# A change to a kernel

A Trainium2 kernel in raw Bass. Each change is traced through the code before it is run; then its result is given, and at the end why.

## The inputs

From the reference program:

~~~python
D_MODEL = 1024
BATCH = 1
SEQ = 256
DEPTH = 2
CTX_LEN = 256
GRID_W = 64
F_GROUPS = 4
F_GROUP_DIM = D_MODEL // 16
F_WIDTH = F_GROUPS * F_GROUP_DIM
G_HEADS = 4
G_HEAD_DIM = D_MODEL // 16
G_WIDTH = G_HEADS * G_HEAD_DIM
CHUNK = 128
A_HEADS = 8
A_NOPE = D_MODEL // 16
A_ROPE = D_MODEL // 32
A_V = D_MODEL // 16
A_QK = A_NOPE + A_ROPE
A_WIDTH = A_HEADS * A_V
Q_LORA = D_MODEL // 4
KV_LORA = D_MODEL // 8
MIX_WIDTH = F_WIDTH + G_WIDTH + A_WIDTH
IN_WIDTH = 2 * F_WIDTH + 3 * G_WIDTH + Q_LORA + KV_LORA + A_ROPE + A_WIDTH
ROPE_BASE = 10000.0
EPS = 1e-6
Q_BLOCK = 128
DEPTH_2 = 1
HEAD_DIM = 64
N_HEADS = 8
DILATED_GROUPS = ((128, 1), (512, 4), (2048, 16))
N_GROUPS = len(DILATED_GROUPS)
ATTN_WIDTH = N_HEADS * HEAD_DIM
CONV_CHANNELS = 512
CONV_WIDTH = 31
D_FF = -(-8 * D_MODEL // (3 * 256)) * 256
ROPE_THETA = 10000.0
BLOCK = 128
LN_EPS = 1e-5
QKV_COLS = N_GROUPS * 3 * ATTN_WIDTH
IN_COLS = QKV_COLS + 2 * CONV_CHANNELS + 2 * D_MODEL
def setup_inputs(seed=0):
    out = dict(first_inputs(seed))
    for name, value in second_inputs(seed + 1).items():
        if name != "x":
            out[name + "_2"] = value
    return out
def setup_inputs(seed=0):
    import zlib
    import numpy as np
    out = dict(_drawn_inputs(seed))
    spreads = {}
    factors = {'ctx': 5.461,
     'b_mod': 5.493,
     'norm_g': 7.166,
     'g_ln_g': 8.0,
     'g_bs': 8.0,
     'q_a_g': 8.0,
     'w_uq': 2.822,
     'kv_a_g': 8.0,
     'q_norm_g': 8.0,
     'k_norm_g': 8.0,
     'conv_b_2': 200.0,
     'conv_ln_g_2': 130.523,
     'conv_ln_b_2': 200.0,
     'ln1_b_2': 2.76,
     'ln2_b_2': 2.884,
     'conv_w_2': 4.691,
     'w_conv_out_2': 3.876}
    for name, (base, spread) in spreads.items():
        noise = np.random.default_rng([zlib.crc32(name.encode()), seed]).standard_normal(out[name].shape)
        drawn = base * np.exp(spread * noise) if base else spread * noise
        out[name] = __import__('jax').numpy.asarray(drawn.astype(out[name].dtype))
    for name, factor in factors.items():
        out[name] = (out[name] * factor).astype(out[name].dtype)
    return out
~~~

## The kernel

This version passes the check below. Parts that the changes do not touch are left out, as marked.

~~~python
import math
from contextlib import ExitStack
import numpy as np
import concourse.bass as bass
from concourse import mybir
F32 = mybir.dt.float32
F32R = mybir.dt.float32r
I32 = mybir.dt.int32
ALU = mybir.AluOpType
ACT = mybir.ActivationFunctionType
AX = mybir.AxisListType
P = 128
D = 1024
T = 256
TT = 512
KD = D // P
# ... lines 17 to 19 left out
LN_EPS = 1e-5
ALPHA = 2.0 ** 0.25
# ... lines 22 to 58 left out
class Sig:
    def __init__(self, sem, step=1):
        self.sem, self.step, self.n, self.at, self.counting = sem, step, 0, {}, True
    def up(self, key=None):
        self.n += self.step
        if key is not None and self.counting:
            self.at[key] = self.n
        return self.sem, self.step
# ... lines 67 to 69 left out
    def now(self):
        return self.sem, self.n
    def __getitem__(self, key):
        return self.sem, (self.at.get(key, 0) if self.counting else self.at[key])
class Eng:
    def __init__(self, e):
        self.e, self.seen = e, {}
    def wait_ge(self, *points):
        top = {}
        for p in points:
            if p is not None:
                top[p[0].name] = max(top.get(p[0].name, p), p, key=lambda x: x[1])
        for name, (sem, v) in top.items():
            if v > self.seen.get(name, 0):
                self.seen[name] = v
                self.e.wait_ge(sem, v)
class Psum:
    def __init__(self, ps):
        self.ps, self.bank, self.freed = ps, {}, {}
# ... lines 89 to 91 left out
    def take(self, key, n=1, hold=False, at=None):
        free = [i for i in (range(9 - n) if at is None else (at,)) if not any(j in self.held for j in range(i, i + n))]
        if not free:
            raise RuntimeError("no PSUM bank is free")
        i = min(free, key=lambda i: (max(self.age[i:i + n]), i))
        self.clock += 1
        self.bank[key] = i
        out = []
        for j in range(i, i + n):
            if self.holder[j] is not None:
                out += self.freed.get(self.holder[j], [])
            self.holder[j], self.age[j] = key, self.clock
            if hold:
                self.held.add(j)
        return out
    def drop(self, key, n=1):
# ... lines 108 to 111 left out
    def give(self, key, *points):
        self.freed[key] = points
    def ap(self, key, n=512, at=0, parts=slice(0, P)):
        b = self.bank.get(key, 0)
        return self.ps[parts, b * 512 + at:b * 512 + at + n]
class Weights:
    def __init__(self, K):
        self.K, self.plan, self.splits, self.rank, self.of, self.given, self.given_raw = K, [], [], [], {}, {}, {}
# ... lines 120 to 122 left out
    def take(self, key, desc, n, split):
        c = self.pos
        self.pos += 1
        if c == len(self.plan):
            self.plan.append((desc, n, split))
            self.rank.append(len(self.splits))
            self.of[key] = c
            if split:
                self.splits.append(c)
        return c
# ... lines 133 to 135 left out
    def hi(self, c):
        s = self.rank[c] % NHL
        return self.K.whi[:, s * CH:s * CH + self.plan[c][1]]
    def lo(self, c):
# ... lines 140 to 152 left out
def geometry(K):
    G = []
    for l in range(2):
# ... lines 156 to 178 left out
        g.V = area(4 * 512).rearrange("p (t n) -> p t n", t=4)
# ... lines 180 to 182 left out
        g.K = area(8 * TT).rearrange("p (h n) -> p h n", h=8)
# ... lines 184 to 195 left out
        G.append(g)
# ... lines 197 to 205 left out
    g.rot = g.P2
# ... lines 207 to 212 left out
    G.append(g)
    return G
XC = slice(256, 512)
# ... lines 216 to 228 left out
    for nm, m, a, b in places:
# ... lines 230 to 232 left out
BESIDE = (halves(*(("agate", m, 2 * m, 2 * m + 1) for m in range(4)), ("ggate", 0, 9, 11), ("gu", 0, 13, 15), ("ggate", 1, 17, 19), ("gu", 1, 21, 23), ("gws", 0, 25, 25)),
          halves(*(("agate", m, 2 * m, 2 * m + 1) for m in range(4)), ("gu", 1, 9, 11), ("gws", 0, 12, 12)))
def fills(i):
    return FILL[i:i + 1] if i < 16 else FILL[16 + (0, 2, 3, 5)[i - 16]:16 + (2, 3, 5, 6)[i - 16]]
def taps_of(n, m):
# ... lines 238 to 244 stand in the diff
        if not split:
            pe.wait_ge(W.landed(c))
            return c, W.raw(c), None
        pe.wait_ge(LO[W.rank[c]])
        return c, W.hi(c), W.lo(c)
    def lin(key, wname, l, cols, kk, xh, xl, N, xw, at=None):
        free = ps.take(key, at=at)
        c, wh, wl = weights(key, (wname, l, tuple(kk), cols), len(kk) * P)
        o = ps.ap(key, N)
        pe.wait_ge(*free)
        for j, k in enumerate(kk):
# ... lines 256 to 263 left out
        W.given[c] = M.now()
    def lin_first(key, wname, l, cols, n, xh, xl, N, xw):
        free = ps.take(key, hold=True)
        c, wh, wl = weights(key, (wname, l, tuple(range(KD)), cols), KD * P)
        o = ps.ap(key, N)
        pe.wait_ge(*free)
# ... lines 270 to 276 left out
    def lin_rest(begun, xh, xl, N, xw):
        key, c, wh, wl, n = begun
# ... lines 279 to 286 left out
        W.given[c] = M.now()
        ps.drop(key)
    def lin_wide(key, wname, cols, xw):
        free = ps.take(key)
        c, wh, wl = weights(key, (wname, 0, tuple(range(KD)), cols), KD * P)
        pe.wait_ge(*free)
# ... lines 293 to 298 left out
        W.given[c] = M.now()
    def lin_many(specs, xw):
        got = []
        for key, wname, l, cols, xh, xl, N in specs:
            free = ps.take(key)
            got.append((weights(key, (wname, l, tuple(range(KD)), cols), KD * P), free))
        for k in range(KD):
            b = slice(k * P, (k + 1) * P)
            pe.wait_ge(xw(k))
            for (key, wname, l, cols, xh, xl, N), ((c, wh, wl), free) in zip(specs, got):
                o = ps.ap(key, N)
                pe.wait_ge(*free)
# ... lines 311 to 317 left out
    def lin_tm(key, wname, l, cols, n, xh, xl, tiles, per, xw, side=None, mid=None):
        free = []
        for t in tiles:
            free += ps.take((*key, t))
        for g in range(0, KD, per):
            kk = range(g, min(g + per, KD))
            c, wh, wl = weights((*key, "w", g // per), (wname, l, tuple(kk), cols), len(kk) * n)
            pe.wait_ge(*free)
# ... lines 326 to 344 left out
    def mod_g(l, n, g):
        key = ("mod", l, n)
        if g == 0:
            pe.wait_ge(*ps.take(key, hold=True))
# ... lines 349 to 368 left out
    def mod_t(l, n):
        key = ("modT", l, n)
        pe.wait_ge(A["row", l, n], *ps.take(key))
# ... lines 372 to 374 left out
    def token_sums(key, nt):
        pe.wait_ge(V[(*key, "acc")], *ps.take((*key, "s")))
# ... lines 377 to 379 left out
    def spread(key, n):
        pe.wait_ge(V[(*key, "dg")], *ps.take((*key, "b"), hold=True))
        e.matmul(ps.ap((*key, "b"), n), C("ones"), K.rs[:, 0:n], start=True, stop=True, skip_group_check=True).then_inc(*M.up((*key, "b")))
    def keep(n):
        pe.wait_ge(V["zero"], *ps.take("keep"))
# ... lines 385 to 400 left out
    def first(i, a):
        nm, m = FIRST[i]
        key = (0, nm, m)
        free = ps.take(key, hold=True) if a == 0 else ()
# ... lines 405 to 407 left out
        pe.wait_ge(*free)
# ... lines 409 to 415 left out
        W.given[c] = M.now()
# ... lines 417 to 429 left out
    def layer(l):
# ... lines 431 to 435 left out
        def spec(nm, m, full=False):
            return (l, nm, m), "w_in", l, (OFF[nm] + P * m, P), XH if full else xh, XL if full else xl, TT if full else N
        def inp(nm, m, full=False):
# ... lines 439 to 500 left out
        def spatial():
            c, ws, _ = weights((l, "gws"), ("g_ws", l, (0, 1, 2, 3), (0, 128)), 512, split=False)
            pe.wait_ge(V[l, "gvn"])
            for m in range(2):
                pe.wait_ge(*ps.take((l, "sp", m)))
# ... lines 506 to 512 left out
        def fourier():
            c, wf, _ = weights((l, "fmix"), ("w_fmix", l, (0, 1), (0, 256)), 512, split=False)
            pe.wait_ge(K.c1["cst"])
            for i, nm in enumerate(("c64", "s64")):
                pe.wait_ge(*ps.take((l, "w12", i)))
# ... lines 518 to 524 left out
            for t in tiles:
                pe.wait_ge(*ps.take((l, "vf", t)))
# ... lines 527 to 533 left out
            for m in range(2):
                pe.wait_ge(*ps.take((l, "dft", m)))
# ... lines 536 to 569 left out
        def scores(i):
# ... lines 571 to 573 left out
            pe.wait_ge(*K.heads_done(l, "q", t // 2, t % 2), *K.heads_done(l, "k", 0), *(K.heads_done(l, "k", 1) if t >= 2 else []), *ps.take(key))
            e.matmul(ps.ap(key, n), g.Q[0:96, t % 2, h, :], g.K[0:96, h, 0:n], start=True, stop=True, skip_group_check=True).then_inc(*M.up(key))
        def turned(i):
            nk = 2 if items[i][0] < 2 else 4
            key = (l, "pT", i)
            pe.wait_ge(V[l, "p", i], *ps.take(key))
# ... lines 580 to 583 left out
        def values(i):
# ... lines 585 to 587 left out
            if h == 0:
                pe.wait_ge(*ps.take(key, hold=True))
# ... lines 590 to 635 left out
        if l == 0:
# ... lines 637 to 639 left out
            pe.wait_ge(V["h", 1, "acc"], *ps.take(key))
            for j in range(4):
                e.matmul(ps.ap(key, 1, j), K.acc[:, j * P:(j + 1) * P], C("ones", 0, 1), start=j == 0, stop=False, skip_group_check=True).then_inc(*M.up("acc1"))
            pe.wait_ge(A["xsq", 1, KD - 1])
            for j in range(4):
                i = e.matmul(ps.ap(key, 1, j), K.sq[:, 512 + j * P:512 + (j + 1) * P], C("ones", 0, 1), start=False, stop=j == 3, skip_group_check=True)
# ... lines 646 to 654 left out
    g = K.G[2]
# ... lines 656 to 658 left out
    for m in range(4):
        lin(("cb", m), "w_in_2", 0, (4608 + 512 + P * m, P), range(KD), x2h, x2l, 256, xt)
        lin(("ca", m), "w_in_2", 0, (4608 + P * m, P), range(KD), x2h, x2l, 256, xt)
    late = []
    def heads2():
# ... lines 664 to 670 stand in the diff
    for gi in range(3):
        for w in range(3):
            lin_tm(("qkv", gi, w), "w_in_2", 0, (gi * 1536 + w * 512, 512), 512, x2h, x2l, [0, 1], 2, xt)
            if late:
                heads2()
            if w < 2:
                late.append((gi, w))
# ... lines 678 to 681 left out
    def scores2(i):
        qb, h = ITEMS2[i]
        w = (qb + 1) * P
        pe.wait_ge(A["heads2"], *(x for y in range(2) for x in ps.take(("s2", i + y), 1 + qb, at=2 * y if qb else None)))
        for gi in range(3):
            for y in range(2):
                r = slice(64 * y, 64 * y + 64)
                n = e.matmul(ps.ap(("s2", i + y), w, gi * w), g.Q2[r, gi, h // 2, qb * P:(qb + 1) * P], g.K2[r, gi, h // 2, 0:w], start=True, stop=True, skip_group_check=True)
        n.then_inc(*M.up(("s2", i)))
    def turned2(i):
        qb = ITEMS2[i][0]
        n = 3 * (qb + 1)
        key = ("p2T", i)
        pe.wait_ge(V["p2", i], *ps.take(key, 1 + qb, at=4 if qb else None))
# ... lines 696 to 699 left out
    def values2(i):
        qb, h = ITEMS2[i]
        nb = qb + 1
        key = ("o2", qb)
        if h == 0:
            pe.wait_ge(*ps.take(key, hold=True, at=7 - qb))
# ... lines 706 to 715 left out
    def conv_sums():
        pe.wait_ge(V["cn", "acc"], *ps.take(("cn", "m")))
        e.matmul(ps.ap(("cn", "m"), 256), C("ones"), K.acc[:, 0:256], start=True, stop=True, skip_group_check=True).then_inc(*M.up(("cn", "m")))
    for i in range(20):
# ... lines 720 to 727 left out
        if i == 8:
            token_sums(("cn2",), 2)
        if i == 9:
            spread(("cn2",), 256)
            ps.drop(("cn2", "b"))
        for what, m in fills(i):
            (gate if what == "gate" else conv_out)(m, None if i < 8 or i > 15 else 6 if i < 13 else 7)
    M.mark("attn2")
    for what, m in FILL[22:]:
        conv_out(m)
    for m in range(0, KD, 2):
        c, wh, wl = weights(("ao", m), ("w_attn_out_2", 0, (0, 1, 2, 3), (P * m, 2 * P)), 1024)
        for y in range(2):
            pe.wait_ge(V["o2"], *ps.take(("ao", m + y)))
            o = ps.ap(("ao", m + y), 256)
            for k in range(4):
                b = slice(256 * k + P * y, 256 * k + P * y + P)
                e.matmul(o, wh[:, b], K.oh[:, k, :], start=k == 0, stop=False, skip_group_check=True)
                e.matmul(o, wh[:, b], K.ol[:, k, :], start=False, stop=False, skip_group_check=True)
# ... lines 747 to 763 stand in the diff
        if 0 in ts:
            down_w[f] = weights(("fd", f), ("w_ffn_down_2", 0, (f,), (0, D)), D)
        c, wh, wl = down_w[f]
        pe.wait_ge(V["f", f])
        for t in ts:
            if f == 0:
                pe.wait_ge(*ps.take(("fd", t), 2, hold=True))
# ... lines 771 to 775 left out
        if 1 in ts:
            W.given[c] = M.now()
    down_w = {}
    for f in range(KF):
# ... lines 780 to 785 left out
        if f < 4:
            t, q = f // 2, f % 2
            pe.wait_ge(A["x3", 4 * q + 3], *ps.take(("x3t", f)))
            for j in range(4):
                i = e.transpose(ps.ap(("x3t", f), P, j * P), K.XT[:, 4 * q + j, 256 + t * P:384 + t * P], C("ident"))
            i.then_inc(*M.up(("x3t", f)))
        if 3 <= f < LAST + 3:
            down(f - 3, (0, 1))
    for t in range(2):
# ... lines 795 to 801 stand in the diff
        for j, i in W.ahead(key, n):
            if j < done[0]:
                continue
            done[0] = j + 1
            ac.wait_ge(W.landed(i), W.given.get(W.splits[j - NHL]) if j >= NHL else None)
            e.activation(W.hi(i), W.raw(i), ACT.Copy).then_inc(*HI.up(j))
    def row(l, n, prev):
        ac.wait_ge(M["mod", l, n], M[("modT", *prev)] if prev else None)
        e.activation(K.modrow[0:96, :], ps.ap(("mod", l, n), 512, parts=slice(0, 96)), ACT.Copy).then_inc(*A.up(("row", l, n)))
        ps.give(("mod", l, n), A.now())
    def square(key, src, z, n, *after):
        ac.wait_ge(*after)
        e.activation(K.sq[:, z * 512:z * 512 + n], src, ACT.Square).then_inc(*A.up(key))
    def make_h(l, k):
        for s in range(2):
# ... lines 817 to 819 left out
            e.activation(hh[:, k, c], K.sq[:, z * 256:(z + 1) * 256], ACT.Identity, bias=K.modcol(l, 0, k, s)).then_inc(*A.up(("hh", l, k, s)))
    ac.wait_ge(K.c0["cst"], V["c32z"])
    e.activation(K.c32.rearrange("p (k n) -> p k n", n=32)[:, :, 0:2], C("cvec").rearrange("p (k n) -> p k n", n=2), ACT.Silu).then_inc(*A.up("c32"))
    for k in range(KD):
        ac.wait_ge(K.x_in[k // 2]["x"])
        square(("xsq", 0, k), XT[:, k, :], k % 2, TT, V["xadd", 0, k - 2] if k >= 2 else None)
    row(0, 2, None)
    ac.wait_ge(M["h", 0, "b"])
    e.activation(K.rb[:, :], ps.ap(("h", 0, "b")), ACT.Copy).then_inc(*A.up("rb"))
# ... lines 829 to 850 left out
    def layer(l):
        g = K.G[l]
# ... lines 853 to 855 left out
        def ckv_take():
            key = (l, "ckv", 0)
            ac.wait_ge(M[key], K.c1["cst"], *bar)
            e.activation(g.ckv, ps.ap(key), ACT.Copy, scale=C("kvag", l, 1)).then_inc(*A.up((l, "ckv")))
            ac.wait_ge(M["h", l, "s"])
            e.activation(K.acc[:, :], ps.ap(key), ACT.Square).then_inc(*A.up((l, "ckvsq")))
# ... lines 862 to 868 left out
        def gate(nm, m, dst):
# ... lines 870 to 872 left out
            e.activation(dst, ps.ap(key, N), ACT.Tanh, scale=0.5).then_inc(*A.up(key))
        def fin(m):
# ... lines 875 to 877 left out
            e.activation(g.fi[:, m, cs], ps.ap(key, N), ACT.Copy).then_inc(*A.up(key))
# ... lines 879 to 882 left out
        for m in range(2):
            key = (l, "cq", m)
            ac.wait_ge(M[key], K.c1["cst"], *bar)
            e.activation(g.cq[:, m, :], ps.ap(key, N), ACT.Copy, scale=C("qag", 2 * l + m, 1)).then_inc(*A.up(key))
            e.activation(K.sq[:, m * 512:m * 512 + N], ps.ap(key, N), ACT.Square).then_inc(*A.up((l, "cqsq", m)))
# ... lines 888 to 901 left out
        if l == 1:
            e.activation(K.rs[0:32, 0:256], ps.ap((l, "kf"), 256, parts=slice(0, 32)), ACT.Copy).then_inc(*A.up((l, "kf")))
            ps.give((l, "kf"), A.now())
        for t in tiles:
            key = (l, "gvkr", t)
            e.activation(g.kr[:, t * 32:(t + 1) * 32], ps.ap(key, 32, 256), ACT.Copy).then_inc(*A.up())
            e.activation(g.gv[:, t * 256:(t + 1) * 256], ps.ap(key, 256), ACT.Copy).then_inc(*A.up((l, "gv", t)))
            ps.give(key, A.now())
        if l == 1:
            ac.wait_ge(M[l, "kfT"])
            e.activation(g.kr[:, 0:64], ps.ap((l, "kfT"), 64), ACT.Copy).then_inc(*A.up((l, "krT")))
            ps.give((l, "kfT"), A.now())
        def kn_take(p, x, *free):
            for y in range(2):
                t = 2 * p + y
                Xy = g.X[x][:, y * 768:(y + 1) * 768].rearrange("p (h d) -> p h d", h=8)
                ac.wait_ge(M[l, "kn", t], V[l, "stat"], *free)
                e.activation(Xy[:, :, 0:64], ps.ap((l, "kn", t)).rearrange("p (h d) -> p h d", h=8), ACT.Copy, scale=g.stat[:, 4 + t:5 + t]).then_inc(*A.up((l, "kn", t)))
                ps.give((l, "kn", t), A.now())
        def q_take(p, x, *free):
            for y in range(2):
                t = 2 * p + y
                ac.wait_ge(M[l, "q", t], V[l, "stat"], *free)
                e.activation(g.X[x][:, y * 768:(y + 1) * 768], ps.ap((l, "q", t), 768), ACT.Copy, scale=g.stat[:, t:t + 1]).then_inc(*A.up((l, "q", t)))
                ps.give((l, "q", t), A.now())
        def squares(nm, p, x, z, *after):
            ac.wait_ge(A.now(), *after)
            e.activation(g.scr[z], g.X[x], ACT.Square).then_inc(*A.up((l, "hsq", nm, p)))
        def heads_T(nm, p, x, y, *after):
# ... lines 931 to 933 left out
            e.activation(dst, ps.ap(key, 512, parts=slice(0, 96)).rearrange("p (h n) -> p h n", h=4), ACT.Copy, scale=C("g" + nm, l, 1, 96)).then_inc(*A.up(key))
            ps.give(key, A.now())
        def w12():
            highs((l, "fmix"))
            for i in range(2):
                key = (l, "w12", i)
                ac.wait_ge(M[key])
                e.activation(g.W12[:, i, :, :], ps.ap(key).rearrange("p (k n) -> p k n", k=2), ACT.Copy).then_inc(*A.up(key))
                ps.give(key, A.now())
        def gv_squares():
            ac.wait_ge(V[l, "gvc"])
            e.activation(g.gsq[:, 0:256 * len(tiles)], g.gv[:, tiles[0] * 256:1024], ACT.Square).then_inc(*A.up((l, "gvsq")))
# ... lines 946 to 988 left out
        def mix_highs(m):
            ac.wait_ge(M["hread", l], V[l, "dftg", m], V[l, "spg", m])
            e.activation(hh[:, m, cs], g.fg[:, m, :], ACT.Copy).then_inc(*A.up((l, "mixh", m)))
            e.activation(hh[:, 2 + m, cs], g.ug[:, m, :], ACT.Copy, scale=0.5).then_inc(*A.up((l, "mixh", 2 + m)))
# ... lines 993 to 1000 left out
        def pt(i):
# ... lines 1002 to 1004 left out
            e.activation(g.PT[:, y * 512:y * 512 + nk * P], ps.ap((l, "pT", i), nk * P), ACT.Copy).then_inc(*A.up((l, "pt", i)))
            ps.give((l, "pT", i), A.now())
        def out(t):
            ac.wait_ge(V[l, "og", t], M["hread", l])
            e.activation(hh[:, 4:8, t * P:(t + 1) * P], g.ag[:, :, t * P - x0:(t + 1) * P - x0], ACT.Copy, scale=0.5).then_inc(*A.up((l, "oh", t)))
# ... lines 1010 to 1041 left out
        for m in range(KD):
# ... lines 1043 to 1046 left out
            else:
                ac.wait_ge(M["hread", l])
                e.activation(hh[:, m, 0:256], XT[:, m, 256:512], ACT.Copy).then_inc(*A.up(("x2h", m)))
# ... lines 1050 to 1060 left out
    for m in range(4):
        highs(("cb", m))
        ac.wait_ge(M["cb", m])
        e.activation(g.Gt[:, m, :], ps.ap(("cb", m), 256), ACT.Tanh, scale=0.5).then_inc(*A.up(("cb", m)))
# ... lines 1065 to 1067 left out
    def heads2():
        gi, w = late.pop(0)
        for t in range(2):
            key = ("tT", gi, w, t)
            ac.wait_ge(M[key])
            e.activation((g.Q2, g.K2)[w][:, gi, :, t * P:(t + 1) * P], ps.ap(key).rearrange("p (j n) -> p j n", j=4), ACT.Copy).then_inc(*A.up(("heads2")))
            ps.give(key, A.now())
    for gi in range(3):
        for w in range(3):
# ... lines 1077 to 1082 left out
            else:
                for t in range(2):
                    ac.wait_ge(M["qkv", gi, w])
                    e.activation(g.V2[:, t, gi, :], ps.ap(("qkv", gi, w, t)), ACT.Copy).then_inc(*A.up("v2"))
                    ps.give(("qkv", gi, w, t), A.now())
    def gate(m):
        highs(("gate", m))
        ac.wait_ge(M["gate", m], V["cu", 3])
        e.activation(g.Gt[:, m, :], ps.ap(("gate", m), 256), ACT.Tanh, scale=0.5).then_inc(*A.up(("gate", m)))
        ps.give(("gate", m), A.now())
    def exps2(i):
# ... lines 1094 to 1097 left out
        e.activation(pb, pb, ACT.Exp, bias=g.st2[:, z:z + 1], scale=0.125, accum_out=g.st2[:, 4 + z:5 + z]).then_inc(*A.up(("exp2", i)))
    def pt2(i):
# ... lines 1100 to 1102 left out
        e.activation(g.P2T[:, y * 768:y * 768 + n], ps.ap(("p2T", i), n), ACT.Copy).then_inc(*A.up(("p2t", i)))
        ps.give(("p2T", i), A.now())
    def out2(qb):
        ac.wait_ge(M["o2", qb])
        e.activation(K.oh[:, :, qb * P:(qb + 1) * P], ps.ap(("o2", qb)).rearrange("p (k n) -> p k n", k=4), ACT.Copy).then_inc(*A.up(("o2", qb)))
    def conv_mean():
        ac.wait_ge(M["cn", "m"])
        e.activation(K.mean[:, :], ps.ap(("cn", "m"), 256), ACT.Copy, scale=1.0 / 512).then_inc(*A.up(("cn", "m")))
        ps.give(("cn", "m"), A.now())
    def conv_spread():
        ac.wait_ge(M["cn2", "b"], V["cnc", 3])
        e.activation(K.mean[:, :], ps.ap(("cn2", "b"), 256), ACT.Copy).then_inc(*A.up(("cn2", "b")))
        ps.give(("cn2", "b"), A.now())
    def conv_tanh(m):
        ac.wait_ge(V["cv", m])
        e.activation(g.U[:, m, 0:256], g.CV[:, m, :], ACT.Tanh, scale=0.5).then_inc(*A.up(("cth", m)))
    def conv_high(m):
        ac.wait_ge(V["cs", m])
        e.activation(K.ch[:, m, :], g.CV[:, m, :], ACT.Copy, scale=0.5).then_inc(*A.up(("ch", m)))
    for i in range(20):
# ... lines 1123 to 1128 left out
        if i == 6:
            for k in range(4):
                ac.wait_ge(V["cnc", k])
                e.activation(K.sq[:, k * 256:k * 256 + 256], g.CV[:, k, :], ACT.Square).then_inc(*A.up(("cnsq", k)))
# ... lines 1133 to 1141 left out
        for what, m in fills(i):
            highs((what, m))
            if what == "gate":
                gate(m)
    out2(1)
    for what, m in FILL[22:]:
        highs((what, m))
    for m in range(KD):
        if m % 2 == 0:
# ... lines 1151 to 1168 stand in the diff
    highs(("fg", 0))
    for k in range(KD):
        z = k % 4 * 256
        ac.wait_ge(V["x3t", k])
        e.activation(hh[:, k, 0:256], K.sq[:, z:z + 256], ACT.Identity, bias=C("l1b", k, 1)).then_inc(*A.up(("x3h", k)))
        if k:
            x3(k - 1)
    x3(KD - 1)
    for m in range(KF):
# ... lines 1178 to 1184 left out
        else:
            e.activation(side[:, 0:256], ps.ap(("fg", m), 256, 256), ACT.Copy).then_inc(*A.up(("fgs", m)))
# ... lines 1187 to 1189 left out
        if m:
            ac.wait_ge(M["up", m])
            e.activation(side[:, 256:512], ps.ap(("up", m), 256, 256), ACT.Copy).then_inc(*A.up(("ups", m)))
        ac.wait_ge(V["fu", m], M["fd", m - 8, 1] if m >= 8 else None)
        e.activation(K.fh[:, m % 8, :], K.AF[:, 512 + z:768 + z], ACT.Copy).then_inc(*A.up(("f", m)))
        if m < 4:
            t, q = m // 2, m % 2
            ac.wait_ge(M["x3t", m])
            e.activation(g.x3t[:, t, 512 * q:512 * q + 512], ps.ap(("x3t", m)), ACT.Copy, scale=ALPHA).then_inc(*A.up(("x3t", m)))
            ps.give(("x3t", m), A.now())
        if 3 <= m < LAST + 3:
            highs(("fd", m - 3))
    highs(("fd", LAST))
    for t in range(2):
# ... lines 1204 to 1210 stand in the diff
        for j, i in W.ahead(key, n):
            if j < done[0]:
                continue
            done[0] = j + 1
            dv.wait_ge(HI[j])
            e.tensor_tensor(W.lo(i), W.raw(i), W.hi(i), ALU.subtract).then_inc(*LO.up(j))
            W.given_raw[i] = LO.now()
    def rsqrt(v, u, w):
        dv.wait_ge(V.now())
        e.tensor_scalar(u.bitcast(I32), v.bitcast(I32), -0.5, 1595932665.0, ALU.mult, ALU.add).then_inc(*V.up())
        for i, (a, c) in enumerate(RSQRT):
            dv.wait_ge(V.now())
            e.tensor_tensor(w, u, u, ALU.mult).then_inc(*V.up())
            dv.wait_ge(V.now())
            e.scalar_tensor_tensor(out=w, in0=w, scalar=a, in1=v, op0=ALU.mult, op1=ALU.mult).then_inc(*V.up())
            dv.wait_ge(V.now())
            e.scalar_tensor_tensor(out=v if i == len(RSQRT) - 1 else u, in0=w, scalar=c, in1=u, op0=ALU.add, op1=ALU.mult).then_inc(*V.up())
    def add_up(src, first, key, *after):
        n = src.free_size()
        a = K.acc[:, 0:n]
        dv.wait_ge(V.now(), *after)
        if first:
            e.tensor_copy(a, src).then_inc(*V.up(key))
        else:
            e.tensor_tensor(a, a, src, ALU.add).then_inc(*V.up(key))
    def bias(l, n):
        key = ("modT", l, n)
# ... lines 1238 to 1246 left out
    def rstd(key, nt, nfeat, eps):
# ... lines 1248 to 1251 left out
        rsqrt(v, u, w)
        dv.wait_ge(V.now())
        e.tensor_tensor(K.rs[:, 0:nt * P].rearrange("p (t n) -> p t n", n=P), C("ident").unsqueeze(1).broadcast_to([P, nt, P]), v.unsqueeze(2).broadcast_to([P, nt, P]),
                        ALU.mult).then_inc(*V.up((*key, "dg")))
    def h_tmp(l, k):
        for s in range(2):
            c = slice(256 * s, 256 * s + 256)
            z = (2 * k + s) % 4
            dv.wait_ge(M["h", l, "b"], V["mod", l, 2 + k // 4], V["mod", l, k // 4], V["h", l, k - 2] if k >= 2 else V["h", l, "acc"])
            e.scalar_tensor_tensor(out=K.sq[:, z * 256:(z + 1) * 256], in0=XT[:, k, c], scalar=K.modcol(l, 1, k, s), in1=ps.ap(("h", l, "b"))[:, c],
# ... lines 1262 to 1264 left out
    def h_low(l, k):
        for s in range(2):
# ... lines 1267 to 1269 left out
            e.scalar_tensor_tensor(out=hl[:, k, c], in0=K.sq[:, z * 256:(z + 1) * 256], scalar=K.modcol(l, 0, k, s), in1=hh[:, k, c], op0=ALU.add, op1=ALU.subtract).then_inc(*V.up(("h", l, k)))
# ... lines 1271 to 1283 left out
    def first_tmp(k):
        for s in range(2):
            c = slice(256 * s, 256 * s + 256)
            dv.wait_ge(A["rb"], V["mod", 0, 2 + k // 4])
            e.scalar_tensor_tensor(out=K.htmp[:, k, c], in0=XT[:, k, c], scalar=K.modcol(0, 1, k, s), in1=K.rb[:, c], op0=ALU.mult, op1=ALU.mult).then_inc(*V.up(("tmp", 0, k, s)))
    def first_low(k):
        for s in range(2):
            c = slice(256 * s, 256 * s + 256)
            dv.wait_ge(A["hh", 0, k, s])
            e.scalar_tensor_tensor(out=hl[:, k, c], in0=K.htmp[:, k, c], scalar=K.modcol(0, 0, k, s), in1=hh[:, k, c], op0=ALU.add, op1=ALU.subtract).then_inc(*V.up(("h", 0, k)))
# ... lines 1294 to 1310 left out
    def layer(l):
# ... lines 1312 to 1317 left out
        for nm, m in FIRST if l == 0 else FIRST[:5]:
# ... lines 1319 to 1323 left out
        for i, nm in enumerate(("gqr", "gkr")):
# ... lines 1325 to 1353 left out
        e.tensor_scalar(mu, mu, -1.0 / 64, None, ALU.mult, ALU.bypass).then_inc(*V.up())
# ... lines 1355 to 1587 left out
        for m in range(KD):
            key = (l, "wout", m)
            lows(key, 4 if l == 0 and m == KD - 1 else 3)
            for s in range(2):
# ... lines 1592 to 1595 left out
                e.scalar_tensor_tensor(out=XT[:, m, c], in0=ps.ap(key)[:, 256 * s - x0:256 * s - x0 + 256], scalar=K.modcol(l, 2, m, s), in1=XT[:, m, c], op0=ALU.mult, op1=ALU.add).then_inc(*V.up((l, "res", m)))
# ... lines 1597 to 1600 left out
            if l == 1:
                dv.wait_ge(A["x2h", m], M["hread", l])
                e.tensor_tensor(hl[:, m, 0:256], XT[:, m, 256:512], hh[:, m, 0:256], ALU.subtract).then_inc(*V.up(("x2", m)))
# ... lines 1604 to 1615 left out
    e.tensor_scalar(C("convw"), C("convw"), 0.5, None, ALU.mult, ALU.bypass).then_inc(*V.up())
# ... lines 1617 to 1634 left out
    def turn(gi, w, t):
        key = ("qkv", gi, w, t)
# ... lines 1637 to 1641 left out
        dv.wait_ge(M["qkv", gi, w], V.now(), M[("tT", gi, w - 1, t) if w else ("tT", gi - 1, 1, t)] if w or gi else None)
        e.tensor_tensor(r1.rearrange("p (h n) -> p h n", n=32), x.rearrange("p (h n) -> p h n", n=32), C("cos2", 32 * t, 32).unsqueeze(1).broadcast_to([P, 16, 32]), ALU.mult).then_inc(*V.up())
        e.tensor_tensor(q4[:, :, 0, :], p4[:, :, 1, :], C("nsin2", 32 * t, 32).unsqueeze(1).broadcast_to([P, 8, 32]), ALU.mult).then_inc(*V.up())
        e.tensor_tensor(q4[:, :, 1, :], p4[:, :, 0, :], C("sin2", 32 * t, 32).unsqueeze(1).broadcast_to([P, 8, 32]), ALU.mult).then_inc(*V.up(("parts", gi, w, t)))
        ps.give(key, V.now())
    for gi in range(3):
# ... lines 1648 to 1654 left out
    def maxes2(i):
# ... lines 1656 to 1666 left out
        e.tensor_scalar(mx, mx, -0.125, None, ALU.mult, ALU.bypass).then_inc(*V.up(("max2", i)))
    def norm2(i):
# ... lines 1669 to 1674 left out
        e.tensor_scalar(pb, pb, sm, None, ALU.mult, ALU.bypass).then_inc(*V.up(("p2", i)))
    def out2(qb):
        dv.wait_ge(A["o2", qb])
        c = slice(qb * P, (qb + 1) * P)
        e.tensor_tensor(K.ol[:, :, c], ps.ap(("o2", qb)).rearrange("p (k n) -> p k n", k=4), K.oh[:, :, c], ALU.subtract).then_inc(*V.up("o2"))
# ... lines 1680 to 1685 left out
    def conv_centre():
        dv.wait_ge(A["cn", "m"])
        for k in range(4):
            e.tensor_tensor(g.CV[:, k, :], g.CV[:, k, :], K.mean[:, :], ALU.subtract).then_inc(*V.up(("cnc", k)))
    def conv_squares():
        for k in range(4):
            add_up(K.sq[:, k * 256:k * 256 + 256], k == 0, ("cn2", "acc"), A["cnsq", k], M["cn", "m"])
    def conv_scale(m):
        dv.wait_ge(A["cn2", "b"], V.now())
        e.scalar_tensor_tensor(out=g.CV[:, m, :], in0=g.CV[:, m, :], scalar=C("cg", m, 1), in1=K.mean[:, :], op0=ALU.mult, op1=ALU.mult).then_inc(*V.up())
        dv.wait_ge(V.now())
        e.tensor_scalar(g.CV[:, m, :], g.CV[:, m, :], C("cb", m, 1), None, ALU.add, ALU.bypass).then_inc(*V.up(("cv", m)))
# ... lines 1698 to 1700 left out
    def conv_low(m):
        dv.wait_ge(A["ch", m], V["cs", m])
        e.scalar_tensor_tensor(out=K.cl[:, m, :], in0=g.CV[:, m, :], scalar=0.5, in1=K.ch[:, m, :], op0=ALU.mult, op1=ALU.subtract).then_inc(*V.up(("ch", m)))
    for i in range(20):
# ... lines 1705 to 1710 left out
        if i == 2:
            assert not taps
            for k in range(4):
                add_up(g.CV[:, k, :], k == 0, ("cn", "acc"), M["h", 1, "s"])
# ... lines 1715 to 1718 left out
        if i == 8:
            rstd(("cn2",), 2, 512, LN_EPS)
# ... lines 1721 to 1729 left out
        for what, m in fills(i):
            if what == "cout":
                conv_out(m)
            else:
                lows((what, m))
    out2(1)
    for what, m in FILL[22:]:
        conv_out(m)
    def merge_low(m):
        dv.wait_ge(A["mg", m])
        e.scalar_tensor_tensor(out=hl[:, m, 0:256], in0=g.Gt[:, m, :], scalar=0.5, in1=hh[:, m, 0:256], op0=ALU.mult, op1=ALU.subtract).then_inc(*V.up(("mg", m)))
    for m in range(KD):
        if m % 2 == 0:
            lows(("ao", m))
        dv.wait_ge(M["ao", m], A["gate", m], M["attn2"])
        e.scalar_tensor_tensor(out=g.Gt[:, m, :], in0=g.Gt[:, m, :], scalar=1.0, in1=ps.ap(("ao", m), 256), op0=ALU.add, op1=ALU.mult).then_inc(*V.up())
        ps.give(("ao", m), V.now())
        dv.wait_ge(V.now())
        e.tensor_tensor(g.Gt[:, m, :], g.Gt[:, m, :], g.Gt[:, 8 + m, :], ALU.add).then_inc(*V.up(("mgs", m)))
# ... lines 1749 to 1771 stand in the diff
        e.scalar_tensor_tensor(out=hl[:, k, 0:256], in0=K.sq[:, z:z + 256], scalar=C("l1b", k, 1), in1=hh[:, k, 0:256], op0=ALU.add, op1=ALU.subtract).then_inc(*V.up(("x3", k)))
# ... lines 1773 to 1779 stand in the diff
    x3_low(KD - 1)
    for m in range(KF):
        z = m % 2 * 256
        lows(("fg", m))
        lows(("up", m))
# ... lines 1785 to 1788 left out
            e.tensor_tensor(h, K.AF[:, z:z + 256], ps.ap(("up", m), 256), ALU.mult).then_inc(*V.up(("fu", m)))
# ... lines 1790 to 1795 left out
            e.tensor_tensor(side[:, 256:512], side[:, 256:512], ps.ap(("up", m), 256), ALU.add).then_inc(*V.up(("upa", m)))
# ... lines 1797 to 1800 left out
        e.tensor_tensor(K.fl[:, m % 8, :], h, K.fh[:, m % 8, :], ALU.subtract).then_inc(*V.up(("f", m)))
# ... lines 1802 to 1804 left out
    for t in range(2):
        nm, v, u, w = (K.nrm[:, 6 * t + i:6 * t + i + 1] for i in (0, 1, 2, 3))
        x, y = g.x3t[:, t, :], g.yt[:, t, :]
        dv.wait_ge(M["fd", KF - 1, t], A["x3t", 2 * t + 1])
        e.tensor_tensor_reduce(x, ps.ap(("fd", t), D), x, 1.0, 0.0, ALU.add, ALU.add, nm).then_inc(*V.up())
        dv.wait_ge(V.now())
        e.tensor_scalar(nm, nm, -1.0 / D, None, ALU.mult, ALU.bypass).then_inc(*V.up(("lnm", t)))
        dv.wait_ge(V.now(), K.l2_in["rows"])
        e.scalar_tensor_tensor(out=y, in0=x, scalar=nm, in1=g.l2g, op0=ALU.add, op1=ALU.mult).then_inc(*V.up())
        dv.wait_ge(A["lnv", t])
        e.tensor_scalar(v, v, 1.0 / D, LN_EPS, ALU.mult, ALU.add).then_inc(*V.up())
        rsqrt(v, u, w)
        dv.wait_ge(V.now())
        for q in range(2):
# ... lines 1819 to 1831 stand in the diff
    for i in range(4):
        e.dma_start(K.XT[:, 2 * i:2 * i + 2, :], K.xin[:, 2 * i * TT:(2 * i + 2) * TT].rearrange("p (k n) -> p k n", k=2)).then_inc(*K.x_in[i].up("x"))
    def piece(i):
        for j in range(4 * i, 4 * i + 4):
            e.dma_start(K.early(j), K.wmod[j]).then_inc(*K.m_in[j].up("in"))
    at = 0
    def chunks(a, b):
        nonlocal at
        for c in range(a, b):
            _, n, split = W.plan[c]
            if c >= NRAW:
                sp.wait_ge((W.given_raw if W.plan[c - NRAW][2] else W.given).get(c - NRAW))
            e.dma_start(W.raw(c), K.wpack[at:at + P * n].rearrange("(p n) -> p n", n=n)).then_inc(*K.s_raw[c % NRAW].up())
            at += P * n
    def mods(q):
        for g in range(4):
            sp.wait_ge(K.mm[("mod", *MODS[q - 1])] if 0 < q < 6 else K.mm["mod", 0, 1] if q == 0 else K.mm[0, "pv", 30])
# ... lines 1849 to 1866 left out
    at_out = W.of[0, "wout", 7] + 1
# ... lines 1868 to 1870 left out
    chunks(at_out, len(W.plan))
    for t in range(2):
        for q in range(2):
            sp.wait_ge(K.dve["y", t, q])
            e.dma_start(K.out[t * P:(t + 1) * P, 512 * q:512 * q + 512], K.G[2].yt[:, t, 512 * q:512 * q + 512]).then_inc(*K.s_out.up("out"))
    sp.wait_ge(K.s_out["out"])
def build(nc, cpack, xin, wpack, wmod, wuq, wukv, l2rows, out):
    with ExitStack() as ctx:
        K = State()
# ... lines 1880 to 1883 left out
        K.cpack, K.xin, K.wpack, K.wmod, K.wuq, K.wukv, K.l2rows, K.out = cpack, xin, wpack, wmod, wuq, wukv, l2rows, out
        K.NAF = 22408
        K.cst = sb("cst", [P, C_SB])
        K.XT = sb("XT", [P, KD, TT])
        K.hx = sb("hx", [P, 2, KD, TT], F32R)
        K.hh, K.hl = K.hx[:, 0, :, :], K.hx[:, 1, :, :]
        K.raw = sb("raw", [P, NRAW * CH])
        K.whi = sb("whi", [P, NHL * CH], F32R)
        K.wlo = sb("wlo", [P, NHL * CH], F32R)
        K.AF = sb("AF", [P, K.NAF])
        K.wk = sb("wk", [P, 1536])
# ... lines 1895 to 1900 stand in the diff
        K.uq = sb("uq", [P, 1536])
        K.c32 = sb("c32", [P, 256])
        K.rtab = sb("rtab", [P, 256])
        K.zero = sb("zero", [P, 256])[:, :]
        pst = ctx.enter_context(nc.psum_tensor("ps", [P, 8 * 512], F32))
        K.htmp = K.AF[:, 16384:20480].rearrange("p (k n) -> p k n", k=KD)
        K.rb = K.AF[:, 20480:20992]
        K.fh, K.fl = K.hh[:, :, 256:512], K.hl[:, :, 256:512]
        K.ch, K.cl = K.hh[:, 0:4, 256:512], K.hl[:, 0:4, 256:512]
        K.oh, K.ol = K.hh[:, 4:8, 256:512], K.hl[:, 4:8, 256:512]
        def const(name, a=0, n=None, parts=P):
# ... lines 1912 to 1914 left out
            return K.cst[0:parts, off + a:off + a + (m - a if n is None else n)]
        def modcol(l, what, k, s):
            c = l * 48 + 8 * (what * 2 + k // 4) + 2 * (k % 4) + s
# ... lines 1918 to 1920 left out
        def mslot(q, g):
            G = K.G[0]
            if q >= 6:
                return G.late[:, 4096 * (q - 6) + 1024 * g:4096 * (q - 6) + 1024 * g + 1024].rearrange("p (k n) -> p k n", k=2)
            return (G.ag[:, 0:2, :], G.ag[:, 2:4, :], G.ug, G.Pb.rearrange("p (a n) -> p a n", a=4)[:, 0:4:3, :])[g]
        def heads_done(l, nm, p, *ys):
            return [x for y in (ys or (0, 1)) for x in (K.dve[l, nm + "T", p, y, 0], K.act[l, nm + "T", p, y, 4])]
        K.C, K.modcol, K.heads_done, K.early, K.mslot = const, modcol, heads_done, early, mslot
        K.mm, K.act, K.dve, K.pool, K.hi, K.lo = sig("mm_done"), sig("act_done"), sig("dve_done"), sig("pool_done"), sig("w_high"), sig("w_low")
        K.s_raw = [sig(f"raw_in{i}", 16) for i in range(NRAW)]
        K.x_in = [sig(f"x_in{i}", 16) for i in range(4)]
        K.m_in = [sig(f"mod_in{i}", 16) for i in range(16)]
        K.mw_in = [sig(f"modw_in{i}", 16) for i in range(8)]
        K.c0, K.c1, K.c2, K.uq_in, K.ukv_in, K.l2_in, K.s_out = (sig(n, 16) for n in ("c0_in", "c1_in", "c2_in", "uq_in", "ukv_in", "l2_in", "out_done"))
        sigs = [K.mm, K.act, K.dve, K.pool, K.hi, K.lo, *K.s_raw, *K.x_in, *K.m_in, *K.mw_in, K.c0, K.c1, K.c2, K.uq_in, K.ukv_in, K.l2_in, K.s_out]
        K.ps, K.W = Psum(pst), Weights(K)
        K.G = geometry(K)
        for program in (tensor_program, sync_program, scalar_program, vector_program, gpsimd_program):
            program(K, Dry())
        plan = K.W.plan
# ... lines 1941 to 1944 left out
        K.W.begin()
# ... lines 1946 to 1971 left out
    for nm, m in (("c64", np.cos(b)), ("s64", np.sin(b))):
# ... lines 1973 to 1982 left out
    ar, ac = (row[:, None] * inv[None]).astype(f32), (col[:, None] * inv[None]).astype(f32)
# ... lines 1984 to 2008 left out
    I = {k: np.asarray(v) for k, v in inputs.items()}
# ... lines 2010 to 2030 left out
    for nm, src in (("gq", "q_norm_g"), ("gk", "k_norm_g")):
# ... lines 2032 to 2042 left out
    for nm, (off, n) in C_AT.items():
# ... lines 2044 to 2071 left out
~~~

## The check

Each version is built for the chip and then run in the instruction-level simulator with its race detector on. The run must end, and the outputs must be finite and agree with the reference within bounds. A version can fail by a data race, a semaphore race, a deadlock, NaN or inf, wrong values, a read of memory that it has not written, or a refusal by the build. The simulator fills memory that was never written with NaN and refuses most reads of bytes that still belong to an earlier tile.

## Change 1, to the kernel above

~~~diff
--- before.py
+++ after.py
@@ -238,7 +238,7 @@
     return [(j, m) for j in range(n)]
 TAPS = [(j, 0) for j in range(8)] + [t for i in range(31) for t in (((i + 8, 0),) if i < 23 else ()) + ((i, 1),)] + [(j, m) for j in range(31) for m in (2, 3)]
 def tensor_program(K, e):
-    pe, M, A, V, LO, W, ps, C = Eng(e), K.mm, K.act, K.dve, K.lo, K.W, K.ps, K.C
+    pe, M, A, V, G, LO, W, ps, C = Eng(e), K.mm, K.act, K.dve, K.pool, K.lo, K.W, K.ps, K.C
     hh, hl = K.hh, K.hl
     def weights(key, desc, n, split=True):
         c = W.take(key, desc, n, split)
@@ -664,7 +664,7 @@
         gi, w = late.pop(0)
         for t in range(2):
             key = ("tT", gi, w, t)
-            pe.wait_ge(K.pool["turn", gi, w, t], *ps.take(key))
+            pe.wait_ge(G["turn", gi, w, t], *ps.take(key))
             for j in range(4):
                 i = e.transpose(ps.ap(key, P, j * P), g.rot[:, t * 1024 + j * P:t * 1024 + (j + 1) * P], C("ident"))
             i.then_inc(*M.up(key))
@@ -747,17 +747,19 @@
                 i = e.matmul(o, wl[:, b], K.oh[:, k, :], start=False, stop=k == 3, skip_group_check=True)
             i.then_inc(*M.up(("ao", m + y)))
         W.given[c] = M.now()
+    def ln1_sum(what, *parts):
+        key = ("ln1", what)
+        free = ps.take(key)
+        for j, (x, there) in enumerate(parts):
+            pe.wait_ge(there, *free)
+            i = e.matmul(ps.ap(key, 256), C("ones"), x, start=j == 0, stop=j == len(parts) - 1, skip_group_check=True)
+        i.then_inc(*M.up(key))
     for m in range(KD):
         lin(("wo", m), "w_o_2", 0, (P * m, P), range(KD), x2h, x2l, 256, lambda k: V["mg", k])
-    def ln_sums(nm):
-        pe.wait_ge(V[nm, "acc"], *ps.take((nm, "m")))
-        e.matmul(ps.ap((nm, "m"), 256), C("ones"), K.acc[:, 0:256], start=True, stop=True, skip_group_check=True).then_inc(*M.up((nm, "m")))
-        pe.wait_ge(*ps.take((nm, "v")))
-        for k in range(KD):
-            pe.wait_ge(A[nm, "sq", k])
-            z = k % 4 * 256
-            e.matmul(ps.ap((nm, "v"), 256), C("ones"), K.sq[:, z:z + 256], start=k == 0, stop=k == KD - 1, skip_group_check=True).then_inc(*M.up((nm, "v", k)))
-    ln_sums("ln1")
+        if m == 4:
+            ln1_sum("c", (K.acc[:, 0:256], G["x1sum", 3]))
+    ln1_sum("m", (K.acc[:, 0:256], G["x1sum", 6]), (K.XT[:, 7, XC], V["x1", 7]))
+    ln1_sum("v", (K.x1[0], G["sqsum", 6]), (K.sq[:, 768:1024], A["x1sq", 7]))
     keep(11)
     xt3 = lambda k: V["x3", k]
     def down(f, ts):
@@ -795,7 +797,7 @@
         for f in range(LAST, KF):
             down(f, (t,))
 def scalar_program(K, e):
-    ac, M, A, V, HI, W, ps, C = Eng(e), K.mm, K.act, K.dve, K.hi, K.W, K.ps, K.C
+    ac, M, A, V, G, HI, W, ps, C = Eng(e), K.mm, K.act, K.dve, K.pool, K.hi, K.W, K.ps, K.C
     hh, hl, XT = K.hh, K.hl, K.XT
     done = [0]
     def highs(key, n=NHL - 1):
@@ -1151,18 +1153,23 @@
             highs(("ao", m))
         ac.wait_ge(V["mgs", m], M["attn2"])
         e.activation(hh[:, m, 0:256], g.Gt[:, m, :], ACT.Copy, scale=0.5).then_inc(*A.up(("mg", m)))
+    def x1_square(m):
+        z = m % 4 * 256
+        ac.wait_ge(V["x1c", m], G["sqsum", m - 4] if m >= 5 else G["sqsum", 1] if m == 4 else None)
+        e.activation(K.sq[:, z:z + 256], K.x1[3] if m == 7 else XT[:, m, XC], ACT.Square).then_inc(*A.up(("x1sq", m)))
     for m in range(KD):
         highs(("wo", m))
+        if m == 5:
+            ac.wait_ge(M["ln1", "c"])
+            e.activation(K.mean[:, :], ps.ap(("ln1", "c"), 256), ACT.Copy, scale=1.0 / 512).then_inc(*A.up(("ln1", "c")))
+            ps.give(("ln1", "c"), A.now())
+            for k in range(3):
+                x1_square(k)
+        if m == 6:
+            for k in range(3, 7):
+                x1_square(k)
     e.dma_start(K.AF[:, 3072:5120], K.l2rows).then_inc(*K.l2_in.up("rows"))
-    def ln_sums(nm):
-        ac.wait_ge(M[nm, "m"])
-        e.activation(K.mean[:, :], ps.ap((nm, "m"), 256), ACT.Copy, scale=1.0 / D).then_inc(*A.up((nm, "m")))
-        ps.give((nm, "m"), A.now())
-        for k in range(KD):
-            z = k % 4 * 256
-            ac.wait_ge(V[nm, "c", k], M[nm, "v", k - 4] if k >= 4 else None)
-            e.activation(K.sq[:, z:z + 256], XT[:, k, XC], ACT.Square).then_inc(*A.up((nm, "sq", k)))
-    ln_sums("ln1")
+    x1_square(7)
     def x3(k):
         z = k % 4 * 256
         e.activation(XT[:, k, XC], K.sq[:, z:z + 256], ACT.Identity, bias=C("l1b", k, 1)).then_inc(*A.up(("x3", k)))
@@ -1204,7 +1211,7 @@
         ac.wait_ge(V["lnm", t])
         e.activation(K.AF[:, 9216:10240], g.x3t[:, t, :], ACT.Square, bias=K.nrm[:, 6 * t:6 * t + 1], accum_out=K.nrm[:, 6 * t + 1:6 * t + 2]).then_inc(*A.up(("lnv", t)))
 def vector_program(K, e):
-    dv, M, A, V, HI, LO, W, ps, C = Eng(e), K.mm, K.act, K.dve, K.hi, K.lo, K.W, K.ps, K.C
+    dv, M, A, V, G, HI, LO, W, ps, C = Eng(e), K.mm, K.act, K.dve, K.pool, K.hi, K.lo, K.W, K.ps, K.C
     hh, hl, XT = K.hh, K.hl, K.XT
     done = [0]
     def lows(key, n=NHL - 2):
@@ -1749,23 +1756,29 @@
         if m:
             merge_low(m - 1)
     merge_low(KD - 1)
+    def x1_centre(m):
+        dv.wait_ge(A["ln1", "c"], V["x1", m], G["x1sum", max(m, 1)] if m < 7 else None)
+        e.tensor_tensor(K.x1[3] if m == 7 else XT[:, m, XC], XT[:, m, XC], K.mean[:, :], ALU.subtract).then_inc(*V.up(("x1c", m)))
     for m in range(KD):
         lows(("wo", m))
         dv.wait_ge(M["wo", m])
-        e.scalar_tensor_tensor(out=XT[:, m, XC], in0=XT[:, m, XC], scalar=ALPHA, in1=ps.ap(("wo", m), 256), op0=ALU.mult, op1=ALU.add).then_inc(*V.up())
+        e.scalar_tensor_tensor(out=XT[:, m, XC], in0=XT[:, m, XC], scalar=ALPHA, in1=ps.ap(("wo", m), 256), op0=ALU.mult, op1=ALU.add).then_inc(*V.up(("x1", m)))
         ps.give(("wo", m), V.now())
-        add_up(XT[:, m, XC], m == 0, ("ln1", "acc"), M["cn2", "s"])
-    def ln_wide(nm):
-        dv.wait_ge(A[nm, "m"])
-        for k in range(KD):
-            e.tensor_tensor(XT[:, k, XC], XT[:, k, XC], K.mean[:, :], ALU.subtract).then_inc(*V.up((nm, "c", k)))
-        v, y, w = K.rs[:, 0:256], K.rs[:, 256:512], K.acc[:, 0:256]
-        dv.wait_ge(M[nm, "v", KD - 1])
-        e.tensor_scalar(v, ps.ap((nm, "v"), 256), 1.0 / D, LN_EPS, ALU.mult, ALU.add).then_inc(*V.up())
-        ps.give((nm, "v"), V.now())
-        rsqrt(v, y, w)
-        return v
-    r = ln_wide("ln1")
+        for k in {5: (0, 1, 2), 6: (3, 4, 5, 6), 7: (7,)}.get(m, ()):
+            x1_centre(k)
+    r, y, w = K.rs[:, 0:256], K.rs[:, 256:512], K.acc[:, 0:256]
+    d, d2 = K.x1[1], K.x1[2]
+    dv.wait_ge(M["ln1", "m"])
+    e.scalar_tensor_tensor(out=d, in0=ps.ap(("ln1", "m"), 256), scalar=1.0 / D, in1=K.mean[:, :], op0=ALU.mult, op1=ALU.subtract).then_inc(*V.up("x1d"))
+    ps.give(("ln1", "m"), V.now())
+    dv.wait_ge(V.now())
+    e.tensor_tensor(d2, d, d, ALU.mult).then_inc(*V.up())
+    dv.wait_ge(V.now())
+    e.tensor_scalar(d2, d2, LN_EPS, None, ALU.subtract, ALU.bypass).then_inc(*V.up())
+    dv.wait_ge(M["ln1", "v"], V.now())
+    e.scalar_tensor_tensor(out=r, in0=ps.ap(("ln1", "v"), 256), scalar=1.0 / D, in1=d2, op0=ALU.mult, op1=ALU.subtract).then_inc(*V.up())
+    ps.give(("ln1", "v"), V.now())
+    rsqrt(r, y, w)
     def x3_low(k):
         z = k % 4 * 256
         dv.wait_ge(A["x3h", k])
@@ -1773,7 +1786,7 @@
     dv.wait_ge(V.now())
     for k in range(KD):
         z = k % 4 * 256
-        dv.wait_ge(A["x3", k - 4] if k >= 4 else None, V.now())
+        dv.wait_ge(A["x3", k - 4] if k >= 4 else None, V.now(), G["x1m", k])
         e.scalar_tensor_tensor(out=K.sq[:, z:z + 256], in0=XT[:, k, XC], scalar=C("l1g", k, 1), in1=r, op0=ALU.mult, op1=ALU.mult).then_inc(*V.up(("x3t", k)))
         if k:
             x3_low(k - 1)
@@ -1819,13 +1832,31 @@
             c = slice(512 * q, 512 * q + 512)
             e.scalar_tensor_tensor(out=y[:, c], in0=y[:, c], scalar=v, in1=g.l2b[:, c], op0=ALU.mult, op1=ALU.add).then_inc(*V.up(("y", t, q)))
 def gpsimd_program(K, e):
-    gp, V, rot = Eng(e), K.dve, K.G[2].rot
+    gp, A, V, G, rot = Eng(e), K.act, K.dve, K.pool, K.G[2].rot
     for gi in range(3):
         for w in range(2):
             for t in range(2):
                 a, b = rot[:, t * 1024:t * 1024 + 512], rot[:, t * 1024 + 512:t * 1024 + 1024]
                 gp.wait_ge(V["parts", gi, w, t])
-                e.tensor_tensor(a, a, b, ALU.add).then_inc(*K.pool.up(("turn", gi, w, t)))
+                e.tensor_tensor(a, a, b, ALU.add).then_inc(*G.up(("turn", gi, w, t)))
+    x, acc = (lambda m: K.XT[:, m, XC]), K.acc[:, 0:256]
+    def x1_sum(m):
+        gp.wait_ge(V["x1", m], G.now(), K.mm["ln1", "c"] if m == 4 else None)
+        e.tensor_tensor(acc, x(0) if m == 1 else acc, x(m), ALU.add).then_inc(*G.up(("x1sum", m)))
+    def sq_sum(m):
+        z = m % 4 * 256
+        gp.wait_ge(A["x1sq", m], G.now())
+        e.tensor_tensor(K.x1[0], K.sq[:, 0:256] if m == 1 else K.x1[0], K.sq[:, z:z + 256], ALU.add).then_inc(*G.up(("sqsum", m)))
+    for m in range(1, 6):
+        x1_sum(m)
+    for m in range(1, 3):
+        sq_sum(m)
+    x1_sum(6)
+    for m in range(3, 7):
+        sq_sum(m)
+    gp.wait_ge(V["x1d"])
+    for k in range(KD):
+        e.tensor_tensor(x(k), x(k) if k < 7 else K.x1[3], K.x1[1], ALU.subtract).then_inc(*G.up(("x1m", k)))
 def sync_program(K, e):
     sp, W = Eng(e), K.W
     e.dma_start(K.cst[:, 0:C_EARLY], K.cpack[:, 0:C_EARLY]).then_inc(*K.c0.up("cst"))
@@ -1895,6 +1926,7 @@
         K.sq, K.rs = K.wk[:, 0:1024], K.wk[:, 1024:1536]
         K.acc = sb("acc", [P, 512])
         K.mean = K.acc[:, 256:512]
+        K.x1 = [K.AF[:, 9216 + 256 * i:9472 + 256 * i] for i in range(4)]
         K.mod = sb("mod", [P, 96])
         K.modrow = sb("modrow", [P, 512])
         K.nrm = sb("nrm", [P, 12])
~~~

### Trace

1. The diff, hunk by hunk.
- Tensor: names `G = K.pool`; the turn wait reads `G[...]`.
- Tensor: `ln_sums` is replaced by `ln1_sum` for "c" (after wo 4), "m" and "v"; one PSUM bank each, 256 columns.
- Scalar: `x1_square`; mean written at m=5, squares 0-2 at m=5, 3-6 at m=6, 7 after the loop; sq slot m%4.
- Vector: keys `("x1", m)`, `x1_centre` at m=5, 6, 7, a new variance from `K.x1[1]`, `K.x1[2]`, and a `G["x1m", k]` wait.
- Gpsimd: x1sum 1-6, sqsum 1-6, x1m 0-7.
- build: `K.x1` = AF 9216:10240, four pieces of 256.

2. Arithmetic. x1sum 3 holds blocks 0+1+2+3 in acc. The ones matmul adds 128 partitions, giving 512 features, and the copy scales by `1.0 / 512`: a provisional centre c. "m" adds acc after x1sum 6 (blocks 0-6) to raw block 7, so 1024 features, and d = sum/D - c. "v" adds `K.x1[0]` after sqsum 6 (squares 0-6) to sq[768:1024], which is block 7 since 7%4=3. Then d2 = d*d - LN_EPS and r = sumsq/D - d2 = variance + eps. x1m subtracts d from x - c, leaving x - mean. The values are right algebraically, and c is close enough to the mean that cancellation is small.

3. Does block 7 stay raw for PE? `x1_centre(7)` writes `K.x1[3]`, so XT[7] keeps x1. PE waits `V["x1", 7]`. The first later writer of XT[7] is x1m 7, behind `V["x1d"]`, whose instruction waited `M["ln1", "m"]`. Ordered.

4. Is raw XT centred before the Pool sum has read it? The centre waits `G["x1sum", max(m, 1)]`: m=0 waits sum 1, which reads x(0); m=3 waits sum 3; m=6 waits sum 6. The sum reading each block is the one awaited. Each centre also waits `V["x1", m]` for the same-engine read-after-write.

5. acc[0:256]. The removed `add_up` carried `M["cn2", "s"]`. Does anything replace it? x1_sum(1) waits `V["x1", 1]`; that vector instruction waited M["wo", 1], a later count of the same PE semaphore, and matmuls complete in program order. So the cn2 read is finished. x1_sum(4) overwrites acc while "c" might read it: `K.mm["ln1", "c"] if m == 4` closes this. Each Pool sum waits `G.now()`, which also meets the GPSIMD page's rule that consecutive Pool instructions are no barrier. rsqrt later uses acc[0:256] as w, after `M["ln1", "m"]`, itself after x1sum 6.

6. K.mean, acc[256:512]. The last old readers are the `conv_scale` instructions on DVE. ACT writes after M["ln1","c"], reached through G x1sum 3 and V x1 3, later than those. Centres wait `A["ln1", "c"]`. No later writer before the d instruction.

7. sq slots. Squares 0-3 fill slots 0-3. Square 4 reuses slot 0, read by sqsum 1, and waits `G["sqsum", 1]`. Square 5 reuses slot 1: sqsum 1. Square 6, slot 2: sqsum 2. Square 7, slot 3: sqsum 3. All match. Earlier conv readers of sq are DVE instructions preceding V["x1c", 0]. Afterwards x3t 0 writes slot 0; sqsum 4 read it, and DVE waited `M["ln1", "v"]`, whose matmul waited G sqsum 6. Slot 3, read by PE, is covered by that same M wait.

8. Could the three-engine loop stop? At m=5: ACT does highs(wo 5), then waits for M "c". PE issued "c" after wo 4 and needs x1sum 3, thus V x1 3, which precedes any centre. ACT writes the mean; DVE has finished lows(wo 5) and x1 5 and centres 0-2 with sums 1, 1, 2. ACT squares 0-2. Pool order is sums 1-5, then sqsum 1, 2: sum 5 needs V x1 5, incremented before centre 0; sqsum 2 needs square 2. Nothing there looks back.
At m=6: x1 6 is issued by DVE before centre 3. Pool sum 6 follows sqsum 2, already possible. Centre 6 waits sum 6, available. Squares 4-6 wait sqsum 1, 1, 2, all earlier. Pool then does sqsum 3-6.
At m=7: highs(wo 7) follows square 6; centre 7 needs no Pool; square 7 waits sqsum 3.

9. Do the weight conversions make a cycle with those waits? In each trip both `highs` and `lows` come before the new waits, and highs runs to NHL-1 against NHL-2 for lows, so lows(wo 5) needs no high from ACT's trip 6. The body of `W.ahead` is left out; the order within a trip is unchanged from what is printed. DVE lows(wo 6) waits at most for ACT's trip 6 highs, which come after squares 0-2, and those need only centres 0-2, issued before. No cycle appears.

10. XT rewritten by Pool in x1m. Readers of centred XT[k], k≤6, are the ACT squares. Pool's sq_sum(6) waited A["x1sq", 6], which covers 0-6. Square 7 reads `K.x1[3]`, which Pool only reads. The DVE writes precede V x1d. x3t k waits `G["x1m", k]`; ACT's x3 write to XT[k] follows V x3t k. Ordered.

11. AF 9216:10240. What lived there is in left-out geometry lines. Are any earlier accesses still pending at the first write, sqsum 1? Attention, conv and Gt users are on PE, ACT and DVE, apart from Pool's own turn adds, which `G.now()` covers. Pool waited A x1sq 1, behind V x1c 1, behind M wo 5 and all merge steps. Everything from before is finished. Nothing in the wo section uses AF except the l2rows DMA at 3072:5120, which is disjoint. In the FFN, x1m 7 precedes V["x3", 7], hence fg 0, hence later AF writers such as x3t; AF 9216 as the final scratch is far later. Each piece is written before its read: [0] by sqsum 1, [1] by d, [2] by d*d, [3] by centre 7.

12. The l2rows DMA is issued on ACT in its old place; ACT has by then seen V x1c 6, later than merge_low 7. Safer than before.

13. PSUM. The eight ao takes and the wo takes precede "c" with least-recent choice, so prior holders are ao or wo keys, all given by DVE. "c" is given by ACT, "m" and "v" by DVE after their reads. One extra take shifts the banks of fg, up and fd; with only pairs held, an adjacent pair still exists among eight banks, and waits follow the holder. "m" and "v" get different banks, so DVE reading "m" does not meet PE writing "v".

14. Legality. Pool operands are all SBUF fp32, three tensors of 256 columns. DVE's two PSUM reads have one PSUM input each. Fp32 matmuls use fp32 for both operands, as "cn" does. `rs` written as r: its old reader was the cn2 spread matmul, older than M["ln1", "v"]. rsqrt begins with a V.now() wait and leaves its result in r; the x3t loop waits V.now().

15. Names. Removed keys (`"acc"`, `"sq"`, `("ln1","v",k)`) have no printed reader left. In dry passes missing keys give 0; every new G key read in the real pass, x1sum 1-6, sqsum 1, 2, 3 and 6, x1m 0-7, is made. The local `G` hides nothing printed, since geometry is reached by `K.G`.

16. Weighing. No fault was met on any buffer, bank or wait chain. The riskiest new access is the in-place centring of XT against Pool's raw sums, closed by `G["x1sum", max(m, 1)]`; next is AF 9216:10240, closed through the semaphore chain despite unseen geometry. The forecast is that the version will pass, with the remaining doubt in the left-out lines.

Verdict before the run: it passes the check (chance of passing: 88 in 100).

### Result

The version passed the check. It also gave the right result on a Trainium2 chip.

## Why change 1 passed

A near version failed with a data race:

~~~text
RaceCondition: Single-core race (core 0)
WRITE(acc) without proper synchronization with prior op READ(acc) which is PE instruction #3621, but this WRITE is only synchronized with PE instructions through #3620.
Prior Instruction I-4196 :  PE Matmult wait:S[pool_done]>=15 out=[dt.float32@ps_set:[[4096, 128], [1, 256]]] in=[dt.float32@acc_set:[[512, 128], [1, 256]], dt.float32@cst_set+86:[[2528, 128], [1, 128]]] start_tensor_calc=True stop_tensor_calc=True tile_size=(128, 128) tile_position=(0, 0)  update:S[mm_done]++1
[cut]
~~~

From that version to this one:

~~~diff
--- before.py
+++ after.py
@@ -1842,5 +1842,5 @@
     x, acc = (lambda m: K.XT[:, m, XC]), K.acc[:, 0:256]
     def x1_sum(m):
-        gp.wait_ge(V["x1", m], G.now())
+        gp.wait_ge(V["x1", m], G.now(), K.mm["ln1", "c"] if m == 4 else None)
         e.tensor_tensor(acc, x(0) if m == 1 else acc, x(m), ALU.add).then_inc(*G.up(("x1sum", m)))
     def sq_sum(m):
~~~

The easiest break is `acc`. The matmul for `ln1_sum("c", ...)` reads `K.acc[:, 0:256]` once `G["x1sum", 3]` is met, and Pool then adds block 4 into the same bytes. `V["x1", 4]` follows matmul ("wo", 4), which PE issues before "c", so it proves nothing about "c". The line that holds is `K.mm["ln1", "c"] if m == 4 else None`.

The near version lacks only that operand. Its message names a read of `acc` by PE instruction #3621, waiting on pool_done>=15: 12 turns plus x1sum 1 to 3. The write to `acc` was synchronized with PE only through #3620. The write is not named, but `x1_sum(4)` is very likely it, since the differing wait applies only at m == 4 and #3620 fits the matmul behind `V["x1", 4]`. Without the wait the provisional centre could include part of block 4.

The rule, from the message and the skill's overview: engines run independently, and a write must wait for the completion of another engine's earlier read of the same bytes.

The "m" read is safe otherwise: x1sum 6 is the last Pool write to `acc`, and `rsqrt` reuses `acc` only after `M["ln1", "m"]`.

The trace in hindsight. Step 5 decided it: it named the overwrite of `acc` by `x1_sum(4)` and the exact operand that orders it. The near run confirms that this wait is needed. Step 16 ranked the XT centring first and did not list `acc` among its riskiest accesses, though the near run shows `acc` to be a place where one missing wait races. The slot table of step 7 and the sum indices of step 4 recount correctly. Step 9 rested on the unseen `W.ahead`, step 11 on the unseen geometry of AF, and step 13 on unseen PSUM holders and the guess "with only pairs held"; the pass settles these for the simulated build, and the right result on the chip agrees.

To carry over. When a running sum is moved to another engine and a matmul reads it midway, check that the next in-place add waits for that matmul or a later one, since waiting for the added block's own matmul, issued earlier, does not cover it.
